# A change to a kernel

A Trainium2 kernel in Tile. Each change is traced through the code before it is run; then its result is given, and at the end why.

## The inputs

From the reference program:

~~~python
D_MODEL = 2048
BATCH = 1
SEQ = 256
DEPTH = 2
N_EVEN = (DEPTH + 1) // 2
N_ODD = DEPTH // 2
SSD_WIDTH = D_MODEL
SSD_HEAD_DIM = 64
SSD_HEADS = SSD_WIDTH // SSD_HEAD_DIM
SSD_GROUPS = 4
SSD_STATE = 128
SSD_CONV = 4
SSD_CHUNK = 256
SSD_CONV_DIM = SSD_WIDTH + 2 * SSD_GROUPS * SSD_STATE
ATT_HEADS = 16
ATT_HEAD_DIM = 128
ATT_WIDTH = ATT_HEADS * ATT_HEAD_DIM
MOBA_BLOCK = 256
MOBA_TOPK = 3
MOBA_Q_CHUNK = 64
ROPE_THETA = 500000.0
ROPE_DIM = ATT_HEAD_DIM // 4
_Z_END = SSD_WIDTH
_XBC_END = _Z_END + SSD_CONV_DIM
_DT_END = _XBC_END + SSD_HEADS
_Q_END = _DT_END + ATT_WIDTH
_K_END = _Q_END + ATT_WIDTH
_V_END = _K_END + ATT_WIDTH
IN0_WIDTH = _V_END + ATT_WIDTH
SPLITS0 = (_Z_END, _XBC_END, _DT_END, _Q_END, _K_END, _V_END)
MIX0_WIDTH = SSD_WIDTH + ATT_WIDTH
S5_WIDTH = D_MODEL
S5_GROUP = 16
S5_GROUPS = S5_WIDTH // S5_GROUP
S5_STATE = 64
S5_SCAN_CHUNK = 128
S5_C_STD = 0.5
DEEPNORM_ALPHA = (2 * DEPTH) ** 0.25
DEEPNORM_BETA = (8 * DEPTH) ** -0.25
~~~

The reference program's inputs, by name, type and shape:

~~~text
x: float32 [1, 256, 2048]
in0_w: float32 [1, 2048, 13344]
conv_w: float32 [1, 4, 3072]
conv_b: float32 [1, 3072]
dt_bias: float32 [1, 32]
a_log: float32 [1, 32]
ssd_d: float32 [1, 32]
ssd_norm_g: float32 [1, 2048]
out0_w: float32 [1, 4096, 2048]
in1_w: float32 [1, 2048, 4096]
s5_lam_re: float32 [1, 128, 64]
s5_lam_im: float32 [1, 128, 64]
s5_log_dt: float32 [1, 128]
s5_b_re: float32 [1, 128, 64, 16]
s5_b_im: float32 [1, 128, 64, 16]
s5_c_re: float32 [1, 128, 16, 64]
s5_c_im: float32 [1, 128, 16, 64]
s5_d: float32 [1, 2048]
glu_w: float32 [1, 2048, 4096]
out1_w: float32 [1, 2048, 2048]
ln_g: float32 [2, 2048]
ln_b: float32 [2, 2048]
~~~

## The kernel

This version passes the check below. Parts that the changes do not touch are left out, as marked.

~~~python
import math
from collections import deque
from contextlib import ExitStack
import numpy as np
import concourse.bass as bass
from concourse import mybir
F32 = mybir.dt.float32
F32R = mybir.dt.float32r
AF = mybir.ActivationFunctionType
OP = mybir.AluOpType
PSUM = bass.MemoryType.PSUM
DRAM = bass.MemoryType.DRAM
P = 128
S = 256
D = 2048
KT = D // P
UK = 2
CU = KT // UK
HK = 4
HU = KT // HK
ALPHA = 4.0 ** 0.25
NKEEP = 6
NEND = 448
NFIRST = 4
WARM0 = 8
WARM1 = 14
WARM2 = 3
# ... lines 28 to 34 stand in the diff
        for s in FLOW if g else HEAD:
            names = [(g, s)] if s != "|" else [(g + 1, "p1")] * 2 * (g + 1 < GROUPS)
            for name in names:
                seen[name] = seen.get(name, -1) + 1
                out.append(name + (seen[name],))
    return out
STREAM = _stream()
EPS = 1e-5
NEG = -1e30
SCALE = 128.0 ** -0.5
MAGIC = 12582912.0
PI_C1 = 6.28125
PI_C2 = float(np.float16(2 * math.pi - PI_C1))
PI_C3 = 2 * math.pi - PI_C1 - PI_C2
PI_LIM = 3.1415925
SLOT = np.array([[8 * (q // 4) + 4 * (q % 2) + 2 * ((q // 2 % 2) ^ h) + q // 2 % 2 for q in range(64)] for h in range(2)])
GORDER = [16 * h + p + 8 * i for h in range(8) for p in range(8) for i in range(2)]
CONST = {}
PARAM = {}
def _fields(table, spec):
    at = 0
    for name, n in spec:
        table[name] = (at, at + n)
        at += n
    return at
NCONST = _fields(CONST, [("ident", 128), ("causal", 256), ("tril", 128), ("inside", 3),
                         ("kmask", 16), ("sgn", 2), ("rope", 128), ("sel", 32)])
NPARAM = _fields(PARAM, [("convw", 96), ("convb", 24), ("normg", 16), ("ln0g", 16), ("ln0b", 16),
                         ("ssdd", 32), ("dtb", 1), ("alog", 1), ("s5d", 64)])
def _constants():
    c = np.zeros((P, NCONST), np.float32)
    def put(name, a):
        lo, hi = CONST[name]
        c[: a.shape[0], lo:hi] = a.reshape(a.shape[0], -1)
    i = np.arange(P)
    put("ident", np.eye(P, dtype=np.float32))
    causal = np.zeros((P, 256), np.float32)
    causal[:, 128:] = np.where(i[None, :] <= i[:, None], 0.0, NEG)
    put("causal", causal)
    put("tril", (i[None, :] >= i[:, None]).astype(np.float32))
    put("inside", (i[:, None] % 4 + np.arange(1, 4)[None, :] < 4).astype(np.float32))
    put("kmask", ((i[:, None] % 4 == 3) & ((i[:, None] // 4) % 16 == np.arange(16)[None, :])).astype(np.float32))
    sg = np.where(i < 64, -1.0, 1.0).astype(np.float32)
    put("sgn", np.stack([sg, -sg], 1))
    inv = np.float32(500000.0) ** (-(np.arange(16, dtype=np.float32) * np.float32(2.0) / np.float32(32)))
    ang = np.arange(S, dtype=np.float32)[:, None] * inv[None, :].astype(np.float32)
    cos, sin = np.cos(ang).astype(np.float32).T, np.sin(ang).astype(np.float32).T
    put("rope", np.concatenate([cos, cos, -sin, sin], 0).T.reshape(2, P, 64).transpose(1, 0, 2))
    put("sel", np.tile(np.eye(32, dtype=np.float32), (2, 1)))
    return c
def _chunk(w):
    k, n = w.shape
    return w.reshape(k // (UK * P), UK, P, n // 512, 512).transpose(3, 0, 2, 1, 4).reshape(-1, P, UK * 512)
def _half(w):
    k, n = w.shape
    return w.reshape(k // (HK * P), HK, P, n // S, S).transpose(3, 0, 2, 1, 4).reshape(-1, P, HK * S)
def _layout(inp):
    f = {k: np.asarray(v) for k, v in inp.items()}
    x = f["x"][0]
    a = {}
    a["consts"] = _constants()
    a["xt"] = np.ascontiguousarray(x.T.reshape(KT, P, S).transpose(1, 0, 2))
    a["xn"] = np.ascontiguousarray(x.reshape(2, P, 4, 512).transpose(2, 1, 0, 3))
    w = f["in0_w"][0]
    z, xs, b, c, dt = w[:, :2048], w[:, 2048:4096], w[:, 4096:4608], w[:, 4608:5120], w[:, 5120:5152]
    q, k, v, g = (w[:, 5152 + 2048 * i : 7200 + 2048 * i] for i in range(4))
    a["wdt"] = np.ascontiguousarray(dt.reshape(KT, P, 32).transpose(1, 0, 2))
    cols = [_half(xs), _half(z)]
    for h in range(4):
        hs = slice(512 * h, 512 * h + 512)
        cols += [_chunk(q[:, hs]), _chunk(k[:, hs]), _chunk(v[:, hs]), _half(g[:, hs])]
    b, c = _chunk(b), _chunk(c)
    first = np.stack([b[:PAIRED], c[:PAIRED]], 1).reshape(-1, P, UK * 512)
    lead = first[:2].reshape(2, P, UK, 512).transpose(2, 1, 0, 3).reshape(UK, P, UK * 512)
    first = np.concatenate([lead, first[2:]], 0)
    a["wi0"] = np.concatenate([first, b[PAIRED:], c[PAIRED:]] + cols, 0)
    w = f["out0_w"][0].reshape(32, P, D)
    order = list(range(16, 28)) + list(range(16)) + list(range(28, 32))
    tail = list(range(16, 32)) + list(range(16))
    a["wo0"] = np.concatenate([_chunk(w[tail if c == 3 else order, :, 512 * c : 512 * c + 512].reshape(4096, 512)) for c in range(4)], 0)
# ... lines 115 to 118 left out
    first = [0, 1, 2, 3, 4, 5, 8, 9, 10, 11, 12, 13, 6, 7, 14, 15]
    w = _chunk(w.reshape(D, 4096))
    a["wglu"] = np.concatenate([w[first], w[16:]], 0)
    a["wo1"] = _chunk(f["out1_w"][0])
    a["lnr"] = np.stack([f["ln_g"][0], f["ln_b"][0], f["ln_g"][1], f["ln_b"][1]])
    pr = np.zeros((P, NPARAM), np.float32)
    def put(name, m):
        lo, hi = PARAM[name]
        pr[: m.shape[0], lo:hi] = m.reshape(m.shape[0], -1)
    ft = list(range(16, 24)) + list(range(16))
    put("convw", f["conv_w"][0].T.reshape(24, P, 4)[ft].transpose(1, 0, 2))
    put("convb", f["conv_b"][0].reshape(24, P)[ft].T)
    put("normg", f["ssd_norm_g"][0].reshape(16, P).T)
    put("ln0g", f["ln_g"][0].reshape(16, P).T)
    put("ln0b", f["ln_b"][0].reshape(16, P).T)
    put("ssdd", np.broadcast_to(f["ssd_d"][0], (P, 32)))
    put("dtb", f["dt_bias"][0][:, None])
    put("alog", f["a_log"][0][:, None])
    def two(m):
        m = np.broadcast_to(m, (128, 64))[GORDER]
        dup = np.concatenate([m.T, m.T], 0)
        pair = m[SLOT].transpose(0, 2, 1).reshape(P, 64)
        return np.concatenate([dup, pair, pair], 1)
    a["s5p"] = np.stack([two(f["s5_lam_re"][0]), two(f["s5_lam_im"][0]), two(f["s5_log_dt"][0][:, None])], 1)
    d = f["s5_d"][0].reshape(128, 16)[GORDER].reshape(64, 2, 16, 1).copy()
    d[1::2] = d[1::2, ::-1].copy()
    put("s5d", np.broadcast_to(d, (64, 2, 16, 4)).reshape(64, P).T)
    a["params"] = pr
    br, bi = (f[n][0][GORDER].transpose(1, 0, 2) for n in ("s5_b_re", "s5_b_im"))
    cr, ci = (f[n][0][GORDER].transpose(2, 0, 1) for n in ("s5_c_re", "s5_c_im"))
    bc = np.stack([np.concatenate([br, bi], 0), np.concatenate([bi, br], 0), np.concatenate([cr, ci], 0)], 1)
    bc = bc.reshape(P, 3, 16, 8, 16).transpose(2, 0, 1, 3, 4)
    cs = np.stack([m.transpose(1, 0, 2)[SLOT] for m in (cr, ci)], 2)
    cs = cs.transpose(0, 3, 2, 1, 4).reshape(P, 2, 16, 4, 16).transpose(2, 0, 1, 3, 4).reshape(16, P, 1, 8, 16)
    a["s5bc"] = np.ascontiguousarray(np.concatenate([bc, cs], 2))
    return a
def trunk(tc, io, out):
    nc = tc.nc
    V, A, G, T = nc.vector, nc.scalar, nc.gpsimd, nc.tensor
    count = [0]
    def nm(s):
        count[0] += 1
        return f"{s}_{count[0]}"
    with ExitStack() as top:
        enter = top.enter_context
        cst = enter(tc.tile_pool(name="cst", bufs=1))
        slot = enter(tc.tile_pool(name="slot", bufs=1))
        st = enter(tc.tile_pool(name="st", bufs=4))
        main = enter(tc.tile_pool(name="main", bufs=1, space=PSUM))
        dram = enter(tc.tile_pool(name="dram", bufs=1, space=DRAM))
        ct = cst.tile([P, NCONST], F32, name="consts")
        pt = cst.tile([P, NPARAM], F32, name="params")
        def C(name):
            lo, hi = CONST[name]
            return ct[:, lo:hi]
        def PR(name):
            lo, hi = PARAM[name]
            return pt[:, lo:hi]
        ident = C("ident")
        def aux():
            return auxp.tile([P, 512], F32, tag="aux", name=nm("aux"))
        def big(tag, shape, dt=F32):
            return slot.tile(shape, dt, tag=tag, name=nm(tag))
        units = []
        tail = {}
        for name in ("wi0", "wo0", "wi1"):
            units += [io[name][i] for i in range(io[name].shape[0])]
        chain = [len(units) + CU]
        units += [io["wglu"][i] for i in range(2 * CU)]
        held_raw = {}
        first = {}
        then = {}
        ahead = []
        start = len(units)
        place = {key: start + i for i, key in enumerate(STREAM)}
        sources = []
        for g in range(GROUPS):
            n1, n2 = ([io["wglu"][CU * (2 + 2 * g + c) + u] for u in range(CU)] for c in range(2))
            sources.append({"a": n1[0:2], "b": n2[0:2], "c": n2[2:4], "d": n1[2:4], "n1": n1[4:], "n2": n2[4:]})
        for g, s, k in STREAM:
# ... lines 199 to 205 stand in the diff
        for g in range(GROUPS):
# ... lines 207 to 222 stand in the diff
        nsplit = [0]
        early = {}
        loaded = []
        conv = []
        splits = {}
        keep = [None, range(0)]
        hold = [None, None]
        room = {}
        gpool = []
        blocks = {}
        added = []
        def prepare(*what):
            with ExitStack() as pin:
                if what[0] == 0:
                    pin.enter_context(tc.issue_after(tail["y"].ins))
                prepared(*what)
        def prepared(g, k, source, kind, name, by):
            if kind == "load":
                t = blocks[g, name, k] = gpool[0].tile([P, UK, 512], F32, tag="block", bufs=8, name=nm("block"))
                dst = t.rearrange("p k n -> p (k n)")
                if g == 0 and name == "a":
                    nc.gpsimd.dma_start(dst, source[by][k])
                else:
                    with tc.issue_after(loaded[-1].ins):
                        loaded.append(nc.sync.dma_start(dst, source[by][k]))
            elif kind == "add":
                with ExitStack() as pin:
                    if added:
                        pin.enter_context(tc.issue_after(added[-1].ins))
                    added.append(nc.gpsimd.dma_start(blocks[g, name, k].rearrange("p k n -> p (k n)"), source[by][k], accum_op=OP.add))
            else:
                V.tensor_tensor(blocks[g, name, k], blocks[g, name, k], blocks[g, by, k], op=OP.add)
        def split_to(i):
            while nsplit[0] <= min(i, len(units) - 1):
                n = nsplit[0]
                for what in first.get(n, ()):
                    prepare(*what)
                if n in early:
                    with tc.issue_after(loaded[-1].ins):
                        early.pop(n)()
                if n in held_raw:
                    raw = blocks[held_raw[n]]
                elif n in room:
                    raw = keep[0].tile([P, UK, 512], F32R, tag=room[n], name=nm("raw")).bitcast(F32)
                else:
                    raw = st.tile([P, UK, 512], F32, tag="raw", name=nm("raw"))
                if n < 2:
                    wh = st.tile([P, UK, 512], F32R, tag="wh", name=nm("wh"))
                    wl = st.tile([P, UK, 512], F32R, tag="wl", name=nm("wl"))
                    for k in range(UK):
                        if k == 0:
                            xpart(n)
                        for lo, hi in ((0, 256), (256, 512)) if n + k == 0 else ((0, 512),):
                            loaded.append(nc.sync.dma_start(raw[:, k, lo:hi], units[n][:, k * 512 + lo : k * 512 + hi]))
                            with tc.issue_after(conv[-2].ins):
                                conv.append(A.activation(wh[:, k, lo:hi], raw[:, k, lo:hi], AF.Copy))
                            with tc.issue_after(conv[-2].ins):
                                conv.append(V.tensor_tensor(wl[:, k, lo:hi], raw[:, k, lo:hi], wh[:, k, lo:hi].bitcast(F32), op=OP.subtract))
                    ready[n] = (wh, wl)
                    nsplit[0] += 1
                    continue
                if n not in held_raw:
                    with ExitStack() as pin:
                        if n >= chain[0]:
                            pin.enter_context(tc.issue_after(loaded[-1].ins))
                        loaded.append(nc.sync.dma_start(raw.rearrange("p k n -> p (k n)"), units[n]))
                pool, th, tl = (keep[0], f"wh{n % 8}", f"wl{n % 8}") if n in keep[1] else (st, "wh", "wl")
                wh = pool.tile([P, UK, 512], F32R, tag=th, name=nm("wh"))
                with ExitStack() as pin:
                    if hold[1] is not None:
                        pin.enter_context(tc.issue_after(hold[1]))
                    high = A.activation(wh, raw, AF.Copy)
                wl = pool.tile([P, UK, 512], F32R, tag=tl, name=nm("wl"))
                with ExitStack() as pin:
                    if hold[0] is not None:
                        pin.enter_context(tc.issue_after(hold[0]))
                    splits[n] = (loaded[-1], high, V.tensor_tensor(wl, raw, wh.bitcast(F32), op=OP.subtract))
                ready[n] = (wh, wl)
                for what in then.get(n, ()):
# ... lines 302 to 309 left out
        lastmm = []
        def run(job, ahead=2):
            with ExitStack() as pin:
                for ins in splits.get(min(unit[0] + ahead, nsplit[0] - 1), ()):
                    pin.enter_context(tc.issue_after(ins.ins))
                if tied[0] and lastmm:
                    pin.enter_context(tc.issue_after(lastmm[-1].ins))
# ... lines 317 to 336 left out
        def xmm(ps, o, wpair, j, hk, start, stop, free=False):
            (xh, xl, xx), k = hk
            wh, wl = wpair
            sl = slice(o * P, o * P + P)
            for i, (l, r) in enumerate(((xh, wh), (xh, wl), (xl, wh))):
                end = T.matmul(ps[o], l[:, k, sl], r[:, j, :], start=start and i == 0, stop=stop and i == 2, skip_group_check=free)
            lastmm[:] = [end]
            return end
        WHOLE = (((0, 1), (0, 1, 2)),)
        def wmm(ps, u, nu, hl, wpair, parts=WHOLE):
            pv = [p.rearrange("p (f n) -> p f n", n=S) for p in ps]
            wh, wl = wpair
            for part in parts:
# ... lines 350 to 356 left out
                for j, o in steps:
                    first, end = u == 0 and j == 0, u == nu - 1 and j == UK - 1
                    (xh, xl, xx), k = hl(u * UK + j)
                    sl = slice(o * P, o * P + P)
                    for i in terms:
                        l, r = ((wh, xh), (wh, xl), (wl, xh))[i]
                        T.matmul(pv[o // 2][:, o % 2, :], l[:, j, sl], r[:, k, :],
                                 start=first and i == 0 and o % 2 == 0, stop=end and i == 2 and o % 2 == 1,
                                 skip_group_check=True)
        def product(kind, hl, nu=CU, prelude=None, first=WHOLE):
            ps = banks()
            for u in range(nu):
# ... lines 369 to 372 left out
                if kind == "w":
                    wmm(ps, u, nu, hl, wpair, first if u == 0 else WHOLE)
                else:
                    last = u == nu - 1
                    steps = [(j, o) for o in range(2) for j in range(UK)] if last else [(j, o) for j in range(UK) for o in range(2)]
                    for j, o in steps:
                        xmm(ps, o, wpair, j, hl(u * UK + j), u == 0 and j == 0, last and j == UK - 1)
# ... lines 380 to 382 left out
        def product_wide(hl, dst, then, order=None):
            for h in range(2):
                ps = banks()
                for u in range(HU):
                    split_to(unit[0] + 3)
                    wh, wl = (w.rearrange("p a n -> p (a n)").rearrange("p (k n) -> p k n", k=HK) for w in ready.pop(unit[0]))
                    steps = [(j, o) for o in range(2) for j in range(HK)] if u == HU - 1 else [(j, o) for j in range(HK) for o in range(2)]
                    for j, o in steps:
                        first, end = u == 0 and j == 0, u == HU - 1 and j == HK - 1
                        (xh, xl, xx), k = hl(u * HK + j)
                        sl = slice(o * P, o * P + P)
                        T.matmul(ps[o], wh[:, j, sl], xx[:, k, :, :].rearrange("p a n -> p (a n)"), start=first, stop=False, skip_group_check=True)
                        lastmm[:] = [T.matmul(ps[o][:, S : 2 * S], wl[:, j, sl], xh[:, k, :], start=False, stop=end, skip_group_check=True)]
                    unit[0] += 1
                    pump(2 * HU - 1 - HU * h - u)
                def total(o, ps=ps, h=h):
                    to = dst()[:, 2 * h + o, :]
                    one, two = ps[o][:, 0:S], ps[o][:, S : 2 * S]
                    if order:
                        to = to.rearrange("p (s t c) -> p t s c", s=4, t=2)
                        one, two = (v.rearrange("p (t s c) -> p t s c", s=4, t=2) for v in (one, two))
                    A.activation(to, one, AF.Copy)
# ... lines 405 to 407 left out
                then(h)
        def product_pair(hl, between, after):
            pss = [banks(), banks()]
            for lo, hi in ((0, CU - 2), (CU - 2, CU)):
                for n, ps in enumerate(pss):
                    for u in range(lo, hi):
                        split_to(unit[0] + 3)
                        wpair = ready.pop(unit[0])
                        for j in range(UK):
                            for o in range(2):
                                xmm(ps, o, wpair, j, hl(u * UK + j), u == 0 and j == 0, u == CU - 1 and j == UK - 1)
# ... lines 419 to 424 left out
        def lead(pss, at, wpair, hk):
            (xh, xl, xx), k = hk
            wh, wl = wpair
            for n, ps in enumerate(pss):
                pv = [p.rearrange("p (f n) -> p f n", n=S) for p in ps]
                with ExitStack() as pin:
                    if at or n:
                        pin.enter_context(tc.issue_after(lastmm[-1].ins))
                    for terms, os in [(t, os) for os in ((range(2), range(2, 4)) if at + n == 0 else (range(4),)) for t in (((wh, xh), (wh, xl)), ((wl, xh),))]:
                        for o in os:
                            sl = slice(o * P, o * P + P)
                            for i, (l, r) in enumerate(terms):
                                lastmm[:] = [T.matmul(pv[o // 2][:, o % 2, :], l[:, n, sl], r[:, k, :],
                                                      start=at == 0 and l is wh and i == 0 and o % 2 == 0, stop=False, skip_group_check=True)]
        def product_two(hl, after):
            pss = [banks(), banks()]
            order = [(n, u) for u in range(PAIRED) for n in range(2)] + [(n, u) for n in range(2) for u in range(PAIRED, CU)]
            for at, (n, u) in enumerate(order):
                split_to(at + 3)
                parts = (((0, 1), (0, 1)), ((0, 1), (2,)))
                if at < 2:
                    lead(pss, at, ready.pop(at), hl(at))
# ... lines 447 to 452 left out
        def product_apart(hl, nu, nk, after, mid=None):
            ps = banks()
            cap = unit[0] + nu + (1 if mid else NFIRST - 1)
            for u in range(nu - nk):
                split_to(min(unit[0] + 3 + u, cap))
                wpair = ready.pop(unit[0])
                for j in range(UK):
                    for o in range(2):
                        xmm(ps, o, wpair, j, hl(u * UK + j), u == 0 and j == 0, False)
# ... lines 462 to 465 left out
            for o in range(2):
                for i in range(nk):
# ... lines 468 to 470 left out
                    with ExitStack() as pin:
                        if mid and o == 1 and i == nk - 1:
                            pin.enter_context(tc.issue_after(mid().ins))
                        for j in range(UK):
                            xmm(ps, o, ready[base + i], j, hl(u * UK + j), u == 0 and j == 0, u == nu - 1 and j == UK - 1)
# ... lines 476 to 487 left out
        def transpose4(dst, srcs):
            for i, s in enumerate(srcs):
                end = T.transpose(dst[:, i * P : i * P + P], s, ident)
# ... lines 491 to 493 left out
        def warm(n):
            px = aux()
            for i in range(n):
                T.matmul(px, idle[:, 0:1].to_broadcast([P, P]), idle.unsqueeze(1).to_broadcast([P, 8, 64]), start=i == 0, stop=i == n - 1)
# ... lines 498 to 509 left out
        with ExitStack() as l0:
# ... lines 511 to 518 left out
            def xpiece(i):
                def go():
                    xr = a4([P, UK, S])
                    nc.sync.dma_start(xr, io["xt"][:, UK * i : UK * i + UK, :])
                    ks = slice(UK * i, UK * i + UK)
# ... lines 524 to 546 left out
            def dt_mm():
# ... lines 548 to 553 left out
                for k in range(KT):
                    T.matmul(pdt, wdp[:, k, :], xh[:, k, :], start=k == 0, stop=False, skip_group_check=True)
                    T.matmul(pdt[:32], wdp[:, k, 0:32], xl[:, k, :], start=False, stop=k == KT - 1, skip_group_check=True)
# ... lines 557 to 559 left out
            def dt_jobs():
# ... lines 561 to 598 left out
                def turn():
# ... lines 600 to 602 left out
                    for t in range(2):
                        T.transpose(px[:, t * 32 : t * 32 + 32], dtv[:, t * P : t * P + P], ident[:32, :32])
                        T.transpose(px[:, 64 + t * 32 : 96 + t * 32], r[:, t * P : t * P + P], ident[:32, :32])
# ... lines 606 to 632 left out
            def cb_job(g):
                def go():
                    px = aux()
                    T.matmul(px[:, 0:256], bT[:, g, 0:P], cT[:, g, :], start=True, stop=True)
                    T.matmul(px[:, 256:384], bT[:, g, P:S], cT[:, g, P:S], start=True, stop=True)
# ... lines 638 to 720 left out
            def phasors(b):
                sl = slice(4 * b, 4 * b + 4)
                cs, p0, p1 = (c2([P, 2, 4, 64]) for _ in range(3))
# ... lines 724 to 728 left out
                while n < 64:
                    m = min(n, 63 - n)
                    for i, p in enumerate((p0, p1)):
                        G.tensor_tensor(p[:, :, :, 0:m], cs[:, :, :, 1 : m + 1],
                                        cs[:, i, :, n : n + 1].unsqueeze(1).to_broadcast([P, 2, 4, m]), op=OP.mult)
                    G.tensor_tensor(cs[:, 0, :, n + 1 : n + 1 + m], p0[:, 0, :, 0:m], p1[:, 1, :, 0:m], op=OP.subtract)
                    G.tensor_tensor(cs[:, 1, :, n + 1 : n + 1 + m], p0[:, 1, :, 0:m], p1[:, 0, :, 0:m], op=OP.add)
# ... lines 736 to 742 left out
            def block_jobs(b):
# ... lines 744 to 784 left out
                def pes():
# ... lines 786 to 794 left out
                    for n, (k, d) in enumerate(pair):
                        cv = d["cv"].rearrange("p (a i) m -> p a i m", i=2)
                        for a in range(4):
                            for i in range(2):
                                at = 64 * (i ^ (a % 2))
                                T.matmul(pk[at : at + 64, 64 * n + a * 16 : 64 * n + a * 16 + 16], d["ev"][:, a, 64 * i : 64 * i + 64], cv[:, a, i, :], start=True, stop=True)
# ... lines 801 to 823 left out
            def xs_jobs(ps, j):
# ... lines 825 to 835 left out
                jobs.extend({0: [cb_job(g) for g in range(4)], 1: dtj[3:] + [trig_job], 2: [table_job]}.get(j, []))
# ... lines 837 to 845 left out
            def head_jobs(k):
                d = couple[k % 2] = {}
                pair = (couple.get(0), d)
# ... lines 849 to 869 left out
                def apply():
                    y = d["y"] = aux()
                    ahead = d["w"]
                    for n, e in ((1, pair[1]), (0, pair[0])):
                        for part in range(2):
                            for i in range(2):
# ... lines 876 to 878 left out
                                with tc.issue_after(ahead.ins):
                                    if part:
                                        ahead = T.matmul(yo[:, 128:256], xs[:, 1, xc], e["df"][:, i, 256:384], start=False, stop=True)
                                    else:
                                        ahead = T.matmul(yo, xs[:, 0, xc], e["df"][:, i, 0:256], start=True, stop=False)
# ... lines 884 to 898 left out
            def rms_job():
                px = aux()[:, 0:S]
                T.matmul(px, ones, ssq, start=True, stop=True)
# ... lines 902 to 941 left out
            def attn_jobs(g, qT, kT, v, sg):
                for hp in range(2):
                    hold = {}
                    def score(i, hp=hp, hold=hold):
                        def go():
# ... lines 947 to 953 left out
                            T.matmul(px[:, 0:128], qT[:, h, 0:P], kT[:, h, 0:P], start=True, stop=True)
                            T.matmul(px[:, 128:384], qT[:, h, P:S], kT[:, h, :], start=True, stop=True)
# ... lines 956 to 977 left out
                    def pv(hp=hp, hold=hold):
                        pT = hold["pT"]
                        px = aux()
                        for i in range(2):
# ... lines 982 to 984 left out
                            T.matmul(po, v[:, 0, hs], pT[:, i, 0:256], start=True, stop=False)
                            T.matmul(po[:, 128:256], v[:, 1, hs], pT[:, i, 256:384], start=False, stop=True)
# ... lines 987 to 1056 left out
        with ExitStack() as lt:
            tp = lt.enter_context(tc.tile_pool(name="tp", bufs=1))
            keep[0], keep[1] = tp, range(unit[0] + 2 * CU - NKEEP, unit[0] + 2 * CU)
            for i in range(4):
                room[unit[0] + 2 * CU + NFIRST + i] = f"wh{(unit[0] + 2 * CU - NKEEP + i) % 8}"
# ... lines 1062 to 1096 left out
            def after0(ps, t):
                def first():
# ... lines 1099 to 1105 left out
                jobs.append(first)
# ... lines 1107 to 1116 left out
            def first_product():
# ... lines 1118 to 1121 left out
                def mm(u, t):
                    for j in range(UK):
                        end["i"] = xmm(ps, t, ready[base + u], j, x1hl(u * UK + j), u == 0 and j == 0, u == CU - 1 and j == UK - 1)
# ... lines 1125 to 1171 left out
        with ExitStack() as l1:
# ... lines 1173 to 1176 left out
            def w1(tag, shape, bufs=2, dt=F32):
                return (ws if tag in ("wt", "um", "rt", "p2") else wk).tile(shape, dt, tag=tag, bufs=bufs, name=nm(tag))
# ... lines 1179 to 1185 left out
            def u_first(ps):
                d = {}
                def take():
                    d["x"] = [w1("p1", [P, 2, 256]).rearrange("p a n -> p (a n)") for t in range(2)]
# ... lines 1190 to 1215 left out
            def ssm(b):
# ... lines 1217 to 1219 left out
                def load():
# ... lines 1221 to 1232 left out
                def enc():
                    px = d["x"] = sp.tile([P, 2, 512], F32, tag="enc", name=nm("enc"))
                    wt, u = d["w"], um[b // 2]
                    for q in range(2):
                        for r in range(2):
                            for e, i, at in tiles:
                                a = 2 * q + e
                                T.matmul(px[64 * at : 64 * at + 64, i, r * 128 + q * 64 : r * 128 + q * 64 + 64],
                                         wt[64 * i : 64 * i + 64, a * P + 64 * r : a * P + 64 * r + 64],
                                         u[64 * i : 64 * i + 64, 4 * b2 + a, :], start=True, stop=True)
                def turned(src):
                    p1, p2 = w1("p1", [P, 2, 256]), w1("p2", [P, 2, 256])
                    for p, t in ((p1, d["cos"]), (p2, d["sin"])):
# ... lines 1246 to 1251 left out
                    return p1, p2
                def rec1():
                    p1, p2 = turned(None)
                    V.tensor_tensor(p1[:, 0], p1[:, 0], p2[:, 1], op=OP.add)
                    V.tensor_tensor(p1[:, 1], p1[:, 1], p2[:, 0], op=OP.subtract)
                    d["p"] = p1
                def rec2():
# ... lines 1259 to 1262 left out
                    p1, p2 = turned(gt)
                    V.tensor_tensor(gt[:, 0], p1[:, 0], p2[:, 1], op=OP.subtract)
                    V.scalar_tensor_tensor(gt[:, 1], p1[:, 1], -1.0, p2[:, 0], op0=OP.mult, op1=OP.subtract)
                def dec():
                    wt, u, gt = d["w"], um[b // 2], d["g"]
                    py = d["y"] = sp.tile([P, 2, 512], F32, tag="dec", name=nm("dec"))
                    for q in range(2):
                        for part in range(3):
                            for e, i, at in tiles:
# ... lines 1272 to 1274 left out
                                if part == 0:
                                    rhs = u[rows, 8 + 2 * b2 + q, :] if e else u[rows, 4 * b2 + a, :]
                                    T.matmul(o, wt[rows, 1024 + 64 * a : 1088 + 64 * a], rhs, start=True, stop=False)
                                else:
                                    k = 512 + 256 * (part - 1) + 64 * (2 * i + q)
                                    n = 64 * (2 * i + q)
                                    T.matmul(o[:, 1:64], wt[rows, k : k + 64], gt[rows, part - 1, n : n + 63], start=False, stop=part == 2)
# ... lines 1282 to 1296 left out
                at(t - 2, load)
# ... lines 1298 to 1318 left out
            def scanned():
                scan.close()
                gpool.append(l1.enter_context(tc.tile_pool(name="gp", bufs=1)))
                for n in ("n1", "n2", "n4"):
# ... lines 1323 to 1341 left out
            def y5hl(k):
                return (y5["h"], y5["l"], y5["x"]), k
# ... lines 1344 to 1365 left out
            sums = [raw_sum("n1", 4, (0, 1), (1, 1), OP.subtract), raw_sum("n2", 5, "n1", (0, 0), OP.subtract),
                    raw_sum("n4", 7, "n2", (1, 0), OP.add), raw_sum("s3", 6, (0, 0), (0, 1), OP.subtract)]
            def between():
                finish()
                for _, what in sorted(ahead, key=lambda x: x[0]):
                    prepare(*what)
                for f, n in zip(sums, ("n1", "n2", "n4", "s3")):
                    jobs.extend([f, operand(n)])
            y2 = {}
            def y2_tile():
                if not y2:
                    y2["h"], y2["l"], y2["x"] = duo("C")
                return y2
            def glu_turn(d, j):
                px = sp.tile([P, 2, 512], F32, tag=("enc", "dec")[j % 2], name=nm("turn"))[:, 0, :]
                transpose4(px, [d["t"][o][:, f * P : f * P + P] for f in range(2) for o in range(2)])
                for f in range(2):
                    pv = px[:, f * S : f * S + S].rearrange("p (t s c) -> p t s c", t=2, s=4)
                    ho, lo = (y2_tile()[n][:, 2 * j + f, :].rearrange("p (t c s) -> p t s c", t=2, s=4) for n in "hl")
                    A.activation(ho, pv, AF.Copy)
                    V.tensor_tensor(lo, pv, ho.bitcast(F32), op=OP.subtract)
            rest = lambda: None
            def glu_jobs(ps, j):
                d = {}
                def gate():
                    sb = w1("gt", [P, 2, 256])
                    t1 = w1("p1", [P, 2, 256])
                    d["t"] = [t1[:, t, :] for t in range(2)]
                    for t in range(2):
                        A.activation(sb[:, t, :], ps[t][:, 256:512], AF.Sigmoid)
                    for t in range(2):
                        V.tensor_tensor(t1[:, t, :], ps[t][:, 0:256], sb[:, t, :], op=OP.mult)
                    d["w"] = t1
                def mix():
                    V.tensor_tensor(d["w"], d["w"], sg1[:, :, 256 * j : 256 * j + 256], op=OP.mult)
                run(gate, 1)
                jobs.extend([mix, rest, lambda: glu_turn(d, j)])
            def glu_parts(parts, j, both=None):
                d = {"t": [parts[t][:, 0:256] for t in range(2)]}
                def gate():
                    if both is not None:
                        A.activation(both[:, :, 256:512], both[:, :, 256:512], AF.Sigmoid)
                        return
                    for t in range(2):
                        A.activation(parts[t][:, 256:512], parts[t][:, 256:512], AF.Sigmoid)
                def mix():
                    if both is not None:
                        V.tensor_tensor(both[:, :, 0:256], both[:, :, 0:256], sg1[:, :, 256 * j : 256 * j + 256], op=OP.mult)
                        V.tensor_tensor(both[:, :, 0:256], both[:, :, 0:256], both[:, :, 256:512], op=OP.mult)
                        return
                    for t in range(2):
                        V.tensor_tensor(parts[t][:, 0:256], parts[t][:, 0:256], sg1[:, t, 256 * j : 256 * j + 256], op=OP.mult)
                        V.tensor_tensor(parts[t][:, 0:256], parts[t][:, 0:256], parts[t][:, 256:512], op=OP.mult)
                return [gate, mix, rest, lambda: glu_turn(d, j)]
            def y2hl(k):
                return (y2["h"], y2["l"], y2["x"]), k
            def whole(ks, t):
                sl = slice(t * P, t * P + P)
                return [(y5["h"][:, k, sl], y5["l"][:, k, sl]) for k in ks]
            def summed(name):
                return [(ops[name][:, 0, k, :], ops[name][:, 1, k, :]) for k in range(4)]
            far = [sg1[:, t, 0:512] for t in range(2)]
            def group(g, X, Y, Z, R):
                e = {}
                def copy(name, tag, ps):
                    def go():
                        e[name] = w1(tag, [P, 2, 256]).rearrange("p a n -> p (a n)")
                        A.activation(e[name], ps, AF.Copy)
                    return go
                def less(t):
                    def go():
                        A.activation(far[t], X, AF.Copy)
                        V.tensor_tensor(far[t], e["z5"], far[t], op=OP.subtract)
                    return go
                def second():
                    for t, ps in enumerate((Z, R)):
                        V.tensor_tensor(far[t], ps, far[t], op=OP.add)
                    jobs.extend(glu_parts(far, 3 + 2 * g, sg1[:, :, 0:512]))
                def one():
# ... lines 1445 to 1456 stand in the diff
                    if g not in made:
                        made[g] = group(g, *[main.tile([P, 512], F32, tag=n, name=nm("main")) for n in names])
                        names = [names[2], names[3], names[1], names[0]]
                    split_to(unit[0] + 3)
                    wh, wl = ready.pop(unit[0])
                    ps, pieces, done = made[g][s]
                    end = 3 if s in ("n1", "n2") else 1
# ... lines 1464 to 1475 stand in the diff
                            run(f)
                        if s == made[g]["second"][0]:
                            run(made[g]["second"][1])
                        if s == "n1":
                            run(made[g]["one"], 1)
                    pump(8)
            product_pair(y5hl, between, glu_jobs)
            product_fast([f"m{(turnno[0] - 1 + i // 2) % 2}{i % 2}" for i in range(4)])
            turnno[0] += 1
            first2 = product("x", y2hl)
        with ExitStack() as l2:
            tp = l2.enter_context(tc.tile_pool(name="tp2", bufs=1))
            keep[0], keep[1] = tp, range(unit[0] + 2 * CU, unit[0] + 3 * CU)
            gb1 = big("A", [P, 4, D])
            endp = l2.enter_context(tc.tile_pool(name="endp", bufs=1, space=PSUM))
            sums = [endp.tile([P, 512], F32, name=f"sum{i}") for i in range(2)]
            flip = endp.tile([2, P], F32, name="flip")
            gbr = tp.tile([2, 2 * NEND], F32, name="gbr")
            pair = tp.tile([P, 2], F32, name="pair")
            rowp = tp.tile([2, P], F32, name="rowp")
            nc.sync.dma_start(gbr, io["lnr"][2:4, 0 : 2 * NEND])
            A.activation(gbr[0:1, :], gbr[0:1, :], AF.Copy, scale=-1.0)
            nc.gpsimd.dma_start(gb1[:, 0, :], lnrow(2))
            nc.gpsimd.dma_start(gb1[:, 1, :], lnrow(3))
            def res1(ps, j, t):
                dst = x1[:, t, 512 * j : 512 * j + 512]
                V.scalar_tensor_tensor(dst, dst, ALPHA, ps[t], op0=OP.mult, op1=OP.add)
                V.bn_stats(st1[:, t, j, :], dst)
            for j in range(3):
                ps = product("x", y2hl, prelude=lambda u: split_to(unit[0] + 3 + u) if j == 2 else None) if j else first2
                for t in range(2):
                    jobs.append(lambda ps=ps, j=j, t=t: res1(ps, j, t))
            def last(ps):
                mr, xv = mr1[:, 1], x1[:, 1]
                for i in range(2):
                    T.matmul(sums[i][:, 0:NEND], ident, xv[:, NEND * i : NEND * i + NEND], start=True, stop=False)
                res1(ps, 3, 1)
                V.bn_aggr(pair, st1[:, 1, :, :].rearrange("p a b -> p (a b)"))
                V.tensor_scalar(pair[:, 1:2], pair[:, 1:2], EPS, None, op0=OP.add)
                A.activation(pair[:, 1:2], pair[:, 1:2], AF.Sqrt)
                T.transpose(flip, pair, ident)
                A.activation(rowp, flip, AF.Copy)
                for i in range(2):
                    T.matmul(sums[i][:, 0:NEND], rowp, gbr[:, NEND * i : NEND * i + NEND], start=False, stop=True)
                cut = [slice(2 * NEND + 576 * i, 2 * NEND + 576 * i + 576) for i in range(2)]
                V.scalar_tensor_tensor(xv[:, cut[0]], xv[:, cut[0]], pair[:, 0:1], gb1[:, 0, cut[0]], op0=OP.subtract, op1=OP.mult)
                V.reciprocal(mr[:, 2:3], pair[:, 1:2])
                done = V.scalar_tensor_tensor(xv[:, cut[0]], xv[:, cut[0]], mr[:, 2:3], gb1[:, 1, cut[0]], op0=OP.mult, op1=OP.add)
                nc.sync.dma_start(out[P:S, cut[0]], xv[:, cut[0]])
                with tc.issue_after(done.ins):
                    V.scalar_tensor_tensor(xv[:, cut[1]], xv[:, cut[1]], pair[:, 0:1], gb1[:, 0, cut[1]], op0=OP.subtract, op1=OP.mult)
                V.scalar_tensor_tensor(xv[:, cut[1]], xv[:, cut[1]], mr[:, 2:3], gb1[:, 1, cut[1]], op0=OP.mult, op1=OP.add)
                for i in range(2):
                    sl = slice(NEND * i, NEND * i + NEND)
                    A.activation(xv[:, sl], sums[i][:, 0:NEND], AF.Copy, scale=mr[:, 2:3])
                    (nc.scalar if i else nc.sync).dma_start(out[P:S, sl], xv[:, sl])
                nc.sync.dma_start(out[P:S, cut[1]], xv[:, cut[1]])
            def after1(ps, t):
                if t:
                    jobs.append(lambda: last(ps))
                    return
                def first():
                    res1(ps, 3, t)
                    norm_stats(st1, mr1, t)()
                    V.scalar_tensor_tensor(mr1[:, t, 3:4], mr1[:, t, 0:1], -1.0, mr1[:, t, 2:3], op0=OP.mult, op1=OP.mult)
                def piece(i):
                    def go():
                        sl = slice(576 * i, min(576 * i + 576, D))
                        xv = x1[:, t, sl]
                        if i == 3:
                            A.activation(xv, xv, AF.Identity, bias=mr1[:, t, 3:4], scale=mr1[:, t, 2:3])
                            G.tensor_tensor(xv, xv, gb1[:, 0, sl], op=OP.mult)
                            G.tensor_tensor(xv, xv, gb1[:, 1, sl], op=OP.add)
                        else:
                            V.scalar_tensor_tensor(xv, xv, mr1[:, t, 0:1], gb1[:, 0, sl], op0=OP.subtract, op1=OP.mult)
                            V.scalar_tensor_tensor(xv, xv, mr1[:, t, 2:3], gb1[:, 1, sl], op0=OP.mult, op1=OP.add)
                        (nc.sync if i % 2 else nc.scalar).dma_start(out[t * P : t * P + P, sl], xv)
                    return go
                jobs.append(first)
# ... lines 1555 to 1558 left out
def kernel(**inputs):
# ... lines 1560 to 1564 left out
    for name, a in _layout(inputs).items():
        arrays[f"in_{name}"] = np.ascontiguousarray(a)
        io[name] = nc.dram_tensor(f"in_{name}", a.shape, mybir.dt.from_np(a.dtype), kind="ExternalInput").ap()
# ... lines 1568 to 1572 left out
~~~

## The check

Each version is built for the chip and then run in the instruction-level simulator with its race detector on. The run must end, and the outputs must be finite and agree with the reference within bounds. A version can fail by a data race, a semaphore race, a deadlock, NaN or inf, wrong values, a read of memory that it has not written, or a refusal by the build. The simulator fills memory that was never written with NaN and refuses most reads of bytes that still belong to an earlier tile. Tile gives a tile its slot at its first write; tiles of one tag take their slots in the order in which the code first writes them, while other ready work may be reordered; a deadlock over slots is found when the kernel is built.

## Change 1, to the kernel above

~~~diff
--- before.py
+++ after.py
@@ -28,7 +28,7 @@
 PAIRED = 4
 GROUPS = 3
 HEAD = "p1 p1 n2 n2 p3 n2 p3 q5 q5 v2 v2 n2 q7 q7 p2 n1 n1 | p4 p4 p2 n1 n1".split()
-FLOW = "q5 q5 n2 n2 p3 v2 v2 n2 p3 q7 q7 n2 p2 n1 n1 | p4 p4 p2 n1 n1".split()
+FLOW = "q5 q5 p3 n2 p3 n2 v2 v2 n2 n2 q7 q7 p2 n1 n1 | p4 p4 p2 n1 n1".split()
 def _stream():
     out, seen = [], {}
     for g in range(GROUPS):
@@ -199,7 +199,7 @@
             if s in ("n1", "n2", "p2"):
                 units.append(sources[g]["d" if s == "p2" else s][k])
             else:
-                held_raw[len(units)] = (g, {"q7": "b", "p3": "c"}.get(s, "a"), k)
+                held_raw[len(units)] = (g, {"q7": "c" if g else "b", "p3": "c"}.get(s, "a"), k)
                 units.append(None)
         def hook(table, g, k, key, off, *what):
             table.setdefault(place[g, key, 0] + off, []).append((g, k, sources[g]) + what)
@@ -207,16 +207,16 @@
             for k in range(2):
                 if g:
                     hook(first, g, k, "p1", k - 2, "load", "a", "a")
-                    hook(first, g, k, "q5", k, "load", "c", "c")
-                    hook(first, g, k, "q5", 2 + k, "load", "b", "b")
-                    hook(first, g, k, "q5", 4 + k, "add", "b", "c")
+                    hook(first, g, k, "p1", 4 + k, "load", "c", "c")
+                    hook(then, g, k, "q5", k, "sum", "a", "c")
+                    hook(then, g, k, "p3", 2 * k, "add", "c", "b")
                 else:
                     ahead.append((k, (g, k, sources[g], "load", "a", "a")))
                     hook(first, g, k, "p1", 1 + k, "load", "c", "c")
                     hook(first, g, k, "p1", 5 + k, "load", "b", "b")
                     hook(first, g, k, "p1", 7 + k, "add", "b", "c")
+                    hook(first, g, k, "v2", k - 1, "sum", "a", "c")
                 hook(then, g, k, "p1", k, "add", "a", "b")
-                hook(first, g, k, "v2", k - 1, "sum", "a", "c")
                 hook(then, g, k, "v2", k, "add", "a", "d")
         units += [io["wo1"][i] for i in range(io["wo1"].shape[0])]
         ready = {}
@@ -1445,12 +1445,13 @@
                     V.tensor_tensor(e["p1"], Y, e["p1"], op=OP.add)
                     copy("c21", "gt", X)()
                     jobs.extend(glu_parts([e["p1"], e["c21"]], 2 + 2 * g))
+                lead = next(s for h, s, k in STREAM if h == g and s in ("n2", "p3"))
                 last2 = max(("n2", "p3", "q7"), key=lambda s: max(i for i, (h, r, k) in enumerate(STREAM) if (h, r) == (g, s)))
                 return {"p1": (X, lambda: whole(range(0, 4), 0), [copy("p1", "p1", X)]), "q5": (Y, lambda: summed("n1"), [copy("z5", "gt", Y)]),
                         "v2": (X, lambda: summed("n2"), [less(0)]), "q7": (X, lambda: summed("s3"), [less(1)]),
                         "p3": (Z, lambda: summed("n4"), []), "p2": (Y, lambda: whole(range(4, 8), 0), []),
                         "p4": (X, lambda: whole(range(4, 8), 1), []), "n1": ((Y, X), None, []), "n2": ((Z, R), None, []),
-                        "second": (last2, second), "one": one}
+                        "second": (last2, second), "one": one, "lead": lead}
             def product_fast(names):
                 made = {}
                 for i, (g, s, k) in enumerate(STREAM):
@@ -1464,12 +1465,12 @@
                     if end == 3:
                         for o in range(2):
                             for j in range(UK):
-                                xmm(ps, o, (wh, wl), j, y5hl(8 + UK * k + j), s == "n2" and k + j == 0, False, True)
+                                xmm(ps, o, (wh, wl), j, y5hl(8 + UK * k + j), s == "n2" and k + j == 0 and (o == 1 or made[g]["lead"] == "n2"), False, True)
                     else:
                         for j in range(UK):
                             h, l = pieces()[UK * k + j]
                             for m, (p, q) in enumerate(((h, wh), (h, wl), (l, wh))):
-                                lastmm[:] = [T.matmul(ps, p, q[:, j, :], start=s in ("p1", "q5", "p2") and k + j + m == 0, stop=False, skip_group_check=True)]
+                                lastmm[:] = [T.matmul(ps, p, q[:, j, :], start=s in ("p1", "q5", "p2", "p3" * (made[g]["lead"] == "p3")) and k + j + m == 0, stop=False, skip_group_check=True)]
                     unit[0] += 1
                     if k == end:
                         for f in done:
~~~

### Trace

1. The hunks, in order.
 - FLOW: p3 moves ahead of n2, and v2, q7 and n2 are reordered. Only groups 1 and 2 use it for their middle part.
 - `held_raw`: q7 of groups 1 and 2 reads block "c" instead of "b".
 - Hooks for g ≥ 1: "c" loads at p1+4+k, the load of "b" and its add of "c" go away, "sum a c" comes after the split of q5 k, and "add c b" comes at p3+2k. The old v2 sum hook moves into the g = 0 branch.
 - `group`: a new entry `lead`, the first of n2/p3 in that group's stream.
 - `product_fast`: the start flags of n2 (banks Z, R) and p3 (bank Z) depend on `lead`.

2. Stream counts. Old FLOW holds q5 2, n2 4, p3 2, v2 2, q7 2, p2 2, n1 4, p4 2. New FLOW is q5 q5 p3 n2 p3 n2 v2 v2 n2 n2 q7 q7 p2 n1 n1 | p4 p4 p2 n1 n1, with the same counts, 20 units plus the two p1 at "|". n2 and n1 run k = 0..3, matching `end = 3`. Unit totals, and so the wo1 positions that follow, do not move. The n2 units take `sources[g][s][k]` by k, so the weights follow the order.

3. Do the block values stay right for g = 1? `hook(then, g, k, "p1", k, "add", "a", "b")` makes a = A+B after p1's split. q5 reads "a" = A+B. After q5 k, the sum makes a = A+B+C, which v2 reads as before. After v2 k the add of "d" gives A+B+C+D for p4. p3 reads c = C. Then c += B, and q7 reads C+B; formerly b = B + C. Same sums.

4. Does the c add land after p3's read and before q7's? p3 0 is FLOW index 2 and p3 1 is index 4, so `place[g,"p3",0] + 2*k` names exactly p3 k. `then` is consulted after `splits[n]` is built, so the ACT copy and Vector subtract of c[k] precede the add in code. The other reader of c, the sum into a, comes at q5 k, index 0 or 1, also earlier. q7 k is index 10 or 11, later. All go through the one tile `blocks[g,"c",k]`, so these orders are tracked dependencies. The accumulating DMA reads DRAM and touches c alone; the Trainium skill's DMA page warns that an accumulate loses writes landing in between, and the only other writer of c is its own load, which the sums wait for.

5. Is c loaded, and in `blocks`, before the q5 sum? p1 of g = 1 is followed by p4 p4 p2 n1 n1, then q5. With p1 at offset 0, p4 is 2, 3, p2 is 4, n1 is 5, 6, q5 is 7, 8. The loads at 4 and 5 precede the sums after 7 and 8. Group 2 has the same shape after "|" in FLOW. The dictionary key exists and the bytes are written.

6. Slots of tag "block", 8 buffers. First writes in order: g0 a0 a1 c0 c1 b0 b1 (slots 0–5), g1 a0 a1 (6, 7), g1 c0 c1, g2 a0 a1, g2 c0 c1. g1 c0 takes a slot that a group 0 tile has released; those of g0 a are released last. Could that earlier load deadlock? The last readers of g0 a are p4 0 and p4 1, at offsets 2 and 3 from g1's p1; their splits are written before the loads at 4 and 5. Those splits wait for the d adds and for `wh`/`wl` slots freed by earlier matmuls, none of which needs a later sync load. The other group 0 blocks are free earlier: g0 c is last read by the v2 sum, and g0 b by q7 of group 0. Both are long finished in code order. The loads on the sync queue sit behind `loaded[-1]`, which is always an earlier load. No cycle forms.

7. Chain of adds on gpsimd: each is issued after `added[-1]`. Order for g = 1 is a+b (p1), then group 0's already issued adds, c+b at p3 0 and p3 1, then a+d at v2 0, 1. The first clause needs a correction: group 0's d adds come at its v2, before g1's p1. Either way each add waits only for reads written earlier, so the chain runs forward.

8. Group 0 hooks. `v2` at k−1 stays under else with the same offset, and within one k it still follows the "add b c" hook. At q5 1 the list is sum 0, then add 1, as before. The sum at v2 k comes after q5 k is split: k = 0 lands before q5 1's split, and reads a0, already split at q5 0.

9. PSUM start flags. For g = 0, HEAD meets n2 first, so `lead` is "n2": n2 starts both banks at k+j = 0, and p3's tuple entry is `"p3" * False` = "", which equals no s. For g = 1, 2, `lead` is "p3": p3 starts Z at k+j+m = 0. Then n2 0 has o = 0 with start False, accumulating on Z, and o = 1 with start True on R. Does any n2 `first_mm` clear p3's partial sum? R is another `[P, 512]` F32 tile, one 2 KiB bank, and per the Trainium skill's PSUM page a first flag clears only its own bank. p3 writes all 128 partitions and 512 columns, so every bit in Z is set when n2 adds. Both Z and R get exactly one start.

10. Bank rotation. `names = [names[2], names[3], names[1], names[0]]` makes Z' = old Y and R' = old X. p3 now writes Z' at index 2, R' at index 3. The readers of old Y and X are in `one`, run directly at n1's k = 3, before q5. The first writes therefore wait for earlier-coded reads. Within p1…p4 the next X' = old Z is read by `second`; that must come before p1 in code.

11. `second`: last2 is the latest of n2 (index 9), p3 (4), q7 (11), giving q7, at k = 1. Is far[1] ready? `done` runs `less(1)` first, then `second`, the same arrangement HEAD already forces. Z and R are complete at index 9. The old trigger was n2 at index 11, so the jobs enter the queue at the same unit and the distance to the next writes of `far` is not shorter: the next v2 end is index 7 instead of 6. z5 in tag "gt" is read by both `less` jobs before c21 is taken. p1 follows index 14, after `second`.

12. X order: p1 start, copy, v2, `less(0)`, q7, `less(1)`, n1 0 and 1, p4, n1 2 and 3 remains. Y: q5 start, z5 copy, p2 start, n1. n4 needed by p3 earlier is an operand built before group 0's p3. `lead` in `group` is a local name; the function `lead` used by `product_two` is untouched.

13. Weighing. The job pacing lines are left out, but the job positions barely move. The riskiest new access is `sum a c` for g ≥ 1, closed by the load at p1+4+k before q5, and next the unstarted n2 on Z, closed by p3's start flag. No fault is found; the forecast is a pass.

Verdict before the run: it passes the check (chance of passing: 90 in 100).

### Result

The version passed the check. It also gave the right result on a Trainium2 chip.

## Why change 1 passed

A near version read memory that it had not written, or went out of bounds:

~~~text
RuntimeError: Attempt to read data for psum tensor main_1863_11687 (id: 265) accessed memory that's potentially conflicting with
  - main_1810_11416 (line 1458, 
~~~

From that version to this one:

~~~diff
--- before.py
+++ after.py
@@ -1446,4 +1446,5 @@
                     copy("c21", "gt", X)()
                     jobs.extend(glu_parts([e["p1"], e["c21"]], 2 + 2 * g))
+                lead = next(s for h, s, k in STREAM if h == g and s in ("n2", "p3"))
                 last2 = max(("n2", "p3", "q7"), key=lambda s: max(i for i, (h, r, k) in enumerate(STREAM) if (h, r) == (g, s)))
                 return {"p1": (X, lambda: whole(range(0, 4), 0), [copy("p1", "p1", X)]), "q5": (Y, lambda: summed("n1"), [copy("z5", "gt", Y)]),
@@ -1451,5 +1452,5 @@
                         "p3": (Z, lambda: summed("n4"), []), "p2": (Y, lambda: whole(range(4, 8), 0), []),
                         "p4": (X, lambda: whole(range(4, 8), 1), []), "n1": ((Y, X), None, []), "n2": ((Z, R), None, []),
-                        "second": (last2, second), "one": one}
+                        "second": (last2, second), "one": one, "lead": lead}
             def product_fast(names):
                 made = {}
@@ -1465,10 +1466,10 @@
                         for o in range(2):
                             for j in range(UK):
-                                xmm(ps, o, (wh, wl), j, y5hl(8 + UK * k + j), s == "n2" and k + j == 0, False, True)
+                                xmm(ps, o, (wh, wl), j, y5hl(8 + UK * k + j), s == "n2" and k + j == 0 and (o == 1 or made[g]["lead"] == "n2"), False, True)
                     else:
                         for j in range(UK):
                             h, l = pieces()[UK * k + j]
                             for m, (p, q) in enumerate(((h, wh), (h, wl), (l, wh))):
-                                lastmm[:] = [T.matmul(ps, p, q[:, j, :], start=s in ("p1", "q5", "p2") and k + j + m == 0, stop=False, skip_group_check=True)]
+                                lastmm[:] = [T.matmul(ps, p, q[:, j, :], start=s in ("p1", "q5", "p2", "p3" * (made[g]["lead"] == "p3")) and k + j + m == 0, stop=False, skip_group_check=True)]
                     unit[0] += 1
                     if k == end:
~~~

The easiest break is the first write to bank Z in groups 1 and 2. With the new `FLOW`, p3 k = 0 (index 2) precedes n2 k = 0 (index 3), and p3 shares Z with n2 through `"p3": (Z, ...)` and `"n2": ((Z, R), None, [])`. In the near version only n2 carries a start, at `s == "n2" and k + j == 0`. So p3's matmuls go to a freshly allocated Z tile without a start and add onto whatever the bank's earlier tile left.

The near run's message fits: a read for a psum tensor `main_1863_11687` that conflicts with `main_1810_11416`, an earlier tile. An accumulating matmul reads its destination. That the tensor is Z of group 1 is likely; the message does not name the pair of instructions.

The passing version starts Z in p3 through `"p3" * (made[g]["lead"] == "p3")`, and holds back n2's start at o = 0 by `(o == 1 or made[g]["lead"] == "n2")`. The second half matters too: a start at n2 would clear the bank's written bits and overwrite p3 0's partial sum (not run). R still gets its start at o = 1. The rule comes from the PSUM skill page and, for the refusal, from the checker's message.

The trace in hindsight. The forecast was right. Step 9 decided it: one start on each of banks Z and R, on its first writer, in each group. False steps: step 7, "group 0's already issued adds" placed after g1's p1 add; the step corrects itself, since group 0's d adds come at its v2, before g1's p1. Step 11, "the next v2 end is index 7 instead of 6": v2 ends at index 7 in the new order and 6 in the old, which recounts correctly, so that stands. Step 10's "p3 now writes Z' at index 2, R' at index 3" is wrong as worded: p3 writes Z' alone, and R' is first written by n2 at index 3; its conclusion is not affected. Step 6's first writes recount: six group 0 tiles, then g1 a in slots 6 and 7, then g1 c. Job pacing in step 13 rested on left-out lines; the result settles that doubt and the slot doubt of step 6 for this build.

To carry over. When a reordering changes which product first writes a shared PSUM bank, check that the start flag moves to the new first matmul and is removed from the old one, bank by bank and for each group's order.
